# Transformer block with gated FFNs, dilated attention, Fourier mixing and layer norms

A Trainium2 kernel in Tile, and a series of changes to it. Each change is traced through the code, then its result is given.

The kernel runs a gated FFN, a mixer that joins dilated attention with a Fourier branch, and a second gated FFN, each followed by a residual sum and a layer norm. `Weights` loads weight pages on the sync queue and `split` turns each into a float32r high part (ScalarE) and low part (VectorE), so that a weight product is three terms summed in PSUM. The inputs of the FFNs and of the mixer are kept transposed in the `xt` pages that `transpose_split` writes through PSUM. SBUF pages share the 46 slots of tag `pg` and PSUM tiles the 8 banks of tag `ps`. Tile makes each reader wait for its writers, while `units`, `kb.pending` and the generator lanes fix the order in which the instructions are traced.

## The inputs

The reference program's inputs, by name, type and shape:

~~~text
x: float32 [1, 1024, 1024]
ln1_g: float32 [1, 1024]
ln1_b: float32 [1, 1024]
ffn1_w_gate: float32 [1, 1024, 2752]
ffn1_w_up: float32 [1, 1024, 2752]
ffn1_w_down: float32 [1, 2752, 1024]
w_in: float32 [1, 1024, 7168]
b_in: float32 [1, 7168]
rel_bias: float32 [32, 12]
w_proj_attn: float32 [1, 512, 1024]
w_proj_fourier: float32 [1, 512, 1024]
w_out: float32 [1, 1024, 1024]
ln2_g: float32 [1, 1024]
ln2_b: float32 [1, 1024]
ffn2_w_gate: float32 [1, 1024, 2752]
ffn2_w_up: float32 [1, 1024, 2752]
ffn2_w_down: float32 [1, 2752, 1024]
ln3_g: float32 [1, 1024]
ln3_b: float32 [1, 1024]
~~~

## The kernel

This version passes the check below.

~~~python
import math
from contextlib import ExitStack
import numpy as np
import concourse.bass as bass
import concourse.tile as tile
from concourse import mybir
from concourse._compat import with_exitstack
F32 = mybir.dt.float32
F32R = mybir.dt.float32r
AF = mybir.ActivationFunctionType
OP = mybir.AluOpType
AX = mybir.AxisListType
P = 128
S = 1024
D = 1024
KD = 8
FF = 2752
NFULL = FF // P
HEAD_DIM = 128
NH = 12
SLOTS = 4
QW = NH * HEAD_DIM
FW = 512
NUM_BUCKETS = 32
MAX_EXACT = 8
MAX_DISTANCE = 1024
NEG_INF = -1e30
LN_EPS = 1e-5
ALPHA = 2.0 ** 0.25
DILATIONS = (1, 4, 16)
HALFW = 64
NOFF = 2 * HALFW + 1
LINE = 512
MID = 256
NPG = 46
NS2 = 8
class Weights:
    def __init__(self, kb, ahead):
        self.kb, self.ahead = kb, ahead
        self.jobs, self.raw, self.parts = [], {}, {}
        self.n_raw = self.n_split = 0
    def add(self, *loads):
        self.jobs.append(loads)
        return len(self.jobs) - 1
    def advance(self, upto):
        upto = min(upto, len(self.jobs))
        while self.n_split < upto:
            while self.n_raw < min(self.n_split + self.ahead, len(self.jobs)):
                self._load()
            self._split()
        while self.n_raw < min(self.n_split + self.ahead - 1, len(self.jobs)):
            self._load()
    def _load(self):
        i = self.n_raw
        t = self.kb.page(f"wr{i}")
        for view, src in self.jobs[i]:
            self.kb.nc.sync.dma_start(view(t), src)
        self.raw[i] = t
        self.n_raw += 1
    def _split(self):
        i = self.n_split
        self.parts[i] = self.kb.split(self.raw.pop(i), f"w{i}")
        self.n_split += 1
    def take(self, i):
        return self.parts.pop(i)
class Builder:
    def __init__(self, ctx, tc):
        self.tc, self.nc = tc, tc.nc
        self.sb = ctx.enter_context(tc.tile_pool(name="sb", bufs=1))
        self.pp = ctx.enter_context(tc.tile_pool(name="pp", bufs=1, space=bass.MemoryType.PSUM))
        self.dr = ctx.enter_context(tc.tile_pool(name="dr", bufs=1, space=bass.MemoryType.DRAM))
        ctx.enter_context(tc.manual_schedule())
        self.lanes = [[], [], []]
        self.wait = [0, 0, 0]
        self.pending = []
        self.todo = []
    def page(self, name, dt=F32):
        return self.sb.tile([P, 1024], dt, name=name, tag="pg", bufs=NPG)
    def half(self, name, dt=F32):
        return self.sb.tile([P, 512], dt, name=name, tag="s2", bufs=NS2)
    def small(self, shape, name, dt=F32, bufs=1):
        return self.sb.tile(shape, dt, name=name, bufs=bufs)
    def bank(self, name):
        return self.pp.tile([P, 512], F32, name=name, tag="ps", bufs=8)
    def split(self, raw, name):
        nc = self.nc
        hi, lo = self.page(name + "h", F32R), self.page(name + "l", F32R)
        nc.scalar.activation(hi, raw, AF.Copy)
        nc.vector.tensor_sub(lo, raw, hi.bitcast(F32))
        return hi, lo
    def spawn(self, lane, gen):
        self.lanes[lane].append(gen)
    def tick(self):
        for i, lane in enumerate(self.lanes):
            if not lane:
                continue
            if self.wait[i] > 0:
                self.wait[i] -= 1
                continue
            try:
                self.wait[i] = (next(lane[0]) or 1) - 1
            except StopIteration:
                lane.pop(0)
    def drain(self):
        while any(self.lanes):
            self.tick()
    def flush_pending(self, n=None):
        k = len(self.pending) if n is None else n
        for _ in range(min(k, len(self.pending))):
            self.pending.pop(0)()
@with_exitstack
def kernel_body(
    ctx: ExitStack,
    tc: tile.TileContext,
    x, ln1_g, ln1_b, ffn1_w_gate, ffn1_w_up, ffn1_w_down, w_in, b_in, rel_bias,
    w_proj_attn, w_proj_fourier, w_out, ln2_g, ln2_b, ffn2_w_gate, ffn2_w_up,
    ffn2_w_down, ln3_g, ln3_b, c_onehot, c_chan, c_pos, out, stage=None,
):
    nc = tc.nc
    kb = Builder(ctx, tc)
    page, half, bank = kb.page, kb.half, kb.bank
    ws = Weights(kb, ahead=3)
    x, out = x[0], out[0]
    units = []
    def as_k(t, kd=KD):
        return t.rearrange("p (k n) -> p k n", k=kd)
    ident = kb.small([P, P], "ident")
    jp = kb.small([P, P], "jp", mybir.dt.int32)
    nc.gpsimd.iota(jp, pattern=[[1, P]], base=0, channel_multiplier=-1)
    nc.vector.tensor_scalar(ident, jp, 0.0, None, op0=OP.is_equal)
    eps = kb.small([P, 1], "eps")
    nc.vector.memset(eps, LN_EPS)
    def bcast_rows(src, n):
        return bass.AP(tensor=src.tensor, offset=src.offset, ap=[[0, P], [1, n]])
    def new_xt(name):
        return {"hi": {}, "lo": {}, "name": name}
    def xt_page(xt, kind, kk, hf):
        key = (kk, hf)
        if key not in xt[kind]:
            xt[kind][key] = page(f"{xt['name']}{kind}{kk}{hf}", F32R)
        return xt[kind][key].rearrange("p (k n) -> p k n", k=2)
    def xt_op(xt, kind, k, hf):
        return xt_page(xt, kind, k // 2, hf)[:, k % 2, :]
    def transpose_split(xt, m, src):
        hf, col = divmod(m, 4)
        cs = slice(col * P, (col + 1) * P)
        for q in range(2):
            ps = bank(f"tp{xt['name']}{m}{q}")
            pv = ps.rearrange("p (k n) -> p k n", k=4)
            for j in range(4):
                k = 4 * q + j
                nc.tensor.transpose(pv[:, j, :], src[:, k * P:(k + 1) * P], ident)
            for a in range(2):
                kk = 2 * q + a
                hi = xt_page(xt, "hi", kk, hf)[:, :, cs]
                lo = xt_page(xt, "lo", kk, hf)[:, :, cs]
                pa = pv[:, 2 * a:2 * a + 2, :]
                nc.scalar.activation(hi, pa, AF.Copy)
                nc.vector.tensor_sub(lo, pa, hi.bitcast(F32))
    TERMS = (("hi", "hi"), ("hi", "lo"), ("lo", "hi"))
    def mm_xt(w, xt, banks, halves=(0, 1), mid=None):
        wv = {"hi": as_k(w[0]), "lo": as_k(w[1])}
        for k in range(KD):
            for ti, (a, b) in enumerate(TERMS):
                for hf in halves:
                    nc.tensor.matmul(banks[hf], wv[a][:, k, :], xt_op(xt, b, k, hf),
                                     start=(k == 0 and ti == 0), stop=(k == KD - 1 and ti == 2))
            kb.tick()
            if k == 3 and mid is not None:
                mid()
    def mm_quarter(w, xt, banks, q):
        wv = {"hi": as_k(w[0]), "lo": as_k(w[1])}
        hf, qq = divmod(q, 2)
        cs = slice(qq * 256, (qq + 1) * 256)
        for k in range(KD):
            for ti, (a, b) in enumerate(TERMS):
                nc.tensor.matmul(banks[hf][:, cs], wv[a][:, k, :], xt_op(xt, b, k, hf)[:, cs],
                                 start=(k == 0 and ti == 0), stop=(k == KD - 1 and ti == 2), skip_group_check=True)
    def norm_stats(acc, banks, name):
        sums = kb.small([P, 4], "lnsum", bufs=4)
        for i in range(2):
            cs = slice(i * 512, (i + 1) * 512)
            nc.vector.scalar_tensor_tensor(acc[:, cs], banks[i], 1.0, acc[:, cs], op0=OP.mult, op1=OP.add,
                                           accum_out=sums[:, i:i + 1])
        nc.vector.tensor_scalar(sums[:, 2:3], sums[:, 0:1], sums[:, 1:2], -1.0 / D, op0=OP.add, op1=OP.mult)
        y = page(name)
        nc.scalar.activation(y, acc, AF.Square, bias=sums[:, 2:3], scale=1.0, accum_out=sums[:, 3:4])
        rs = kb.small([P, 1], "lnrs", bufs=4)
        nc.scalar.activation(rs, sums[:, 3:4], AF.Sqrt, bias=eps, scale=1.0 / D)
        return y, acc, sums[:, 2:3], rs
    def norm_apply(st, gt, bt, parts=1):
        y, acc, nmean, rs = st
        nc.vector.reciprocal(rs, rs)
        n = D // parts
        for i in range(parts):
            cs = slice(i * n, (i + 1) * n)
            nc.vector.scalar_tensor_tensor(y[:, cs], acc[:, cs], nmean, gt[:, cs], op0=OP.add, op1=OP.mult)
            nc.vector.scalar_tensor_tensor(y[:, cs], y[:, cs], rs, bt[:, cs], op0=OP.mult, op1=OP.add)
            yield y, cs
    def boundary(m, acc, banks, consts, name, done, xt):
        st = norm_stats(acc, banks, f"{name}{m}")
        def apply():
            for _ in norm_apply(st, *consts):
                pass
            done(m, st[0])
        kb.todo.append([apply, lambda: transpose_split(xt, m, st[0])])
        if m >= 1:
            kb.todo[m - 1][0]()
        if m >= 2:
            kb.todo[m - 2][1]()
        if m == 7:
            kb.pending += [kb.todo[7][0], kb.todo[6][1], kb.todo[7][1]]
            kb.todo = []
    def ln_consts(g, b, name):
        gt, bt = page(name + "g"), page(name + "b")
        nc.sync.dma_start(gt, bcast_rows(g, D))
        nc.sync.dma_start(bt, bcast_rows(b, D))
        return gt, bt
    def ffn_units(tag, get_xt, w_gate, w_up, w_down, get_acc, on_tile, before_last):
        w_gate, w_up, w_down = w_gate[0], w_up[0], w_down[0]
        NCH = NFULL + 1
        TAIL = FF - NFULL * P
        groups = [list(range(3 * i, 3 * i + 3)) for i in range(7)]
        groups[-1].append(NFULL)
        hid = {}
        accs = {}
        def cols(w, c):
            return w.rearrange("(k p) n -> p k n", p=P)[:, :, c * P:(c + 1) * P]
        def job_in(c):
            if c < NFULL:
                return [ws.add((as_k, cols(w, c))) for w in (w_gate, w_up)]
            r0 = NFULL * P
            src = [w.rearrange("(k p) n -> p k n", p=P)[:, :, r0:FF] for w in (w_gate, w_up)]
            return [ws.add((lambda t: as_k(t)[:, :, :TAIL], src[0]),
                           (lambda t: as_k(t)[:, :, TAIL:], src[1]))]
        def job_down(c):
            if c < NFULL:
                return ws.add((lambda t: t, w_down[c * P:(c + 1) * P, :]))
            return ws.add((lambda t: t[:TAIL], w_down[NFULL * P:FF, :]),
                          (lambda t: t[TAIL:], w_down[NFULL * P:FF, :]))
        def silu(c, banks):
            s = []
            for hf in range(2):
                t = half(f"s{tag}{c}{hf}")
                nc.scalar.activation(t, banks[hf], AF.Silu)
                s.append(t)
            return s
        def hidden(c, s, banks):
            hi, lo = page(f"hh{tag}{c}", F32R), page(f"hl{tag}{c}", F32R)
            for hf in range(2):
                cs = slice(hf * 512, (hf + 1) * 512)
                nc.vector.scalar_tensor_tensor(s[hf], s[hf], 0.5, banks[hf], op0=OP.mult, op1=OP.mult)
                nc.scalar.activation(hi[:, cs], s[hf], AF.Copy)
                nc.vector.tensor_sub(lo[:, cs], s[hf], hi[:, cs].bitcast(F32))
            hid[c] = (hi, lo)
        def gu_first(c, jobs):
            def run():
                xt = get_xt()
                g = [bank(f"g{tag}{c}{i}") for i in range(2)]
                u = [bank(f"u{tag}{c}{i}") for i in range(2)]
                w = [ws.take(j) for j in jobs]
                if tag == "a":
                    mm_quarter(w[0], xt, g, 0)
                    kb.flush_pending(2)
                    mm_quarter(w[0], xt, g, 1)
                    mm_quarter(w[1], xt, u, 0)
                    kb.flush_pending(2)
                    mm_quarter(w[1], xt, u, 1)
                    mm_quarter(w[0], xt, g, 2)
                    kb.flush_pending()
                    mm_quarter(w[0], xt, g, 3)
                else:
                    kb.flush_pending(1)
                    mm_xt(w[0], xt, g, (0,))
                    kb.flush_pending(1)
                    mm_xt(w[1], xt, u, (0,), kb.flush_pending)
                    mm_xt(w[0], xt, g, (1,))
                ws.advance(jobs[-1] + 2)
                s = silu(c, g)
                mm_xt(w[1], xt, u, (1,))
                hidden(c, s, u)
            return run
        state = {}
        def gate(c, j):
            def run():
                b = [bank(f"g{tag}{c}{i}") for i in range(2)]
                mm_xt(ws.take(j), get_xt(), b)
                state[c] = silu(c, b)
            return run
        def up(c, j):
            def run():
                b = [bank(f"u{tag}{c}{i}") for i in range(2)]
                mm_xt(ws.take(j), get_xt(), b)
                hidden(c, state.pop(c), b)
            return run
        def gu_tail(c, j):
            def run():
                b = [bank(f"g{tag}{c}{i}") for i in range(2)]
                mm_xt(ws.take(j), get_xt(), b)
                ht = page(f"ht{tag}", F32R)
                for hf in range(2):
                    cs = slice(hf * 512, (hf + 1) * 512)
                    s, u = half(f"ts{tag}{hf}"), half(f"tu{tag}{hf}")
                    nc.scalar.activation(s[:TAIL], b[hf][:TAIL], AF.Silu)
                    nc.scalar.activation(u[:TAIL], b[hf][TAIL:], AF.Copy)
                    nc.vector.scalar_tensor_tensor(s[:TAIL], s[:TAIL], 0.5, u[:TAIL],
                                                   op0=OP.mult, op1=OP.mult)
                    nc.scalar.activation(ht[:TAIL, cs], s[:TAIL], AF.Copy)
                    nc.vector.tensor_sub(ht[TAIL:, cs], s[:TAIL], ht[:TAIL, cs].bitcast(F32))
                hid[c] = ht
            return run
        def down(gi, jobs):
            chunks = groups[gi]
            last = gi == len(groups) - 1
            def run():
                if last:
                    before_last()
                wd = [ws.take(j) for j in jobs]
                for m in range(8):
                    ms = slice(m * P, (m + 1) * P)
                    b = [bank(f"d{tag}{gi}{m}{i}") for i in range(2)]
                    terms = []
                    for c, (wh, wl) in zip(chunks, wd):
                        if c < NFULL:
                            hh, hl = hid[c]
                            terms += [(hh[:, ms], wh), (hh[:, ms], wl), (hl[:, ms], wh)]
                        else:
                            terms += [(hid[c][:, ms], wh), (hid[c][:TAIL, ms], wl[:TAIL])]
                    for ti, (h, w) in enumerate(terms):
                        for i in range(2):
                            nc.tensor.matmul(b[i], h, w[:, i * 512:(i + 1) * 512],
                                             start=ti == 0, stop=ti == len(terms) - 1)
                    if gi == 0:
                        accs[m] = get_acc(m)
                    if last:
                        on_tile(m, accs.pop(m), b)
                        continue
                    for i in range(2):
                        a = accs[m][:, i * 512:(i + 1) * 512]
                        if gi == 0:
                            nc.vector.scalar_tensor_tensor(a, a, ALPHA, b[i], op0=OP.mult, op1=OP.add)
                        else:
                            nc.vector.tensor_add(a, a, b[i])
                for c in chunks:
                    hid.pop(c)
            return run
        order = []
        for gi, chunks in enumerate(groups):
            for n, c in enumerate(chunks):
                order.append(("gu", c))
                if gi and n == (0 if gi < len(groups) - 1 else len(chunks) - 1):
                    order.append(("d", gi - 1))
        order.append(("d", len(groups) - 1))
        for kind, i in order:
            if kind == "gu":
                jobs = job_in(i)
                if i == 0:
                    units.append((jobs, gu_first(i, jobs)))
                elif i == NFULL:
                    units.append((jobs, gu_tail(i, jobs[0])))
                else:
                    units.append((jobs[:1], gate(i, jobs[0])))
                    units.append((jobs[1:], up(i, jobs[1])))
            else:
                jobs = [job_down(c) for c in groups[i]]
                units.append((jobs, down(i, jobs)))
    xt1 = new_xt("x")
    x_nat = {}
    def load_x(m):
        t = page(f"x{m}")
        nc.sync.dma_start(t, x[m * P:(m + 1) * P, :])
        x_nat[m] = t
    LN = {}
    yt1 = new_xt("y")
    y_spill = kb.dr.tile([S, D], F32, name="y_spill")
    def ln1_done(m, y):
        if stage == "ln1":
            nc.gpsimd.dma_start(out[m * P:(m + 1) * P, :], y)
        nc.gpsimd.dma_start(y_spill[m * P:(m + 1) * P, :], y)
    def ln1_tile(m, acc, banks):
        boundary(m, acc, banks, LN[1], "y1_", ln1_done, yt1)
    ffn_units("a", lambda: xt1, ffn1_w_gate, ffn1_w_up, ffn1_w_down,
              lambda m: x_nat[m], ln1_tile,
              lambda: LN.__setitem__(1, ln_consts(ln1_g, ln1_b, "ln1")))
    w_in, b_in = w_in[0], b_in[0]
    w_pa, w_pf, w_out = w_proj_attn[0], w_proj_fourier[0], w_out[0]
    COL_Q, COL_K, COL_V = 0, QW, 2 * QW
    COL_U, COL_G = 3 * QW, 3 * QW + FW
    scale = HEAD_DIM ** -0.5
    b_cols = kb.small([P, 56], "b_cols")
    lines_d = kb.dr.tile([NH, 3, LINE], F32, name="lines_d")
    shear_d = [kb.dr.tile([P, LINE], F32, name=f"shear{h}") for h in range(NH)]
    def mixer_consts():
        raw = half("b_raw")[:56, :P]
        nc.gpsimd.dma_start(raw, b_in.rearrange("(j p) -> j p", p=P))
        ps = bank("b_ps")
        nc.tensor.transpose(ps[:, :56], raw, ident[:56, :56])
        nc.vector.tensor_copy(b_cols, ps[:, :56])
        rb = kb.small([NUM_BUCKETS, NH], "rb")
        oh = half("oh")[:NUM_BUCKETS, :3 * NOFF]
        nc.gpsimd.dma_start(rb, rel_bias)
        nc.gpsimd.dma_start(oh, c_onehot.rearrange("b g o -> b (g o)"))
        ps = bank("ln_ps")
        nc.tensor.matmul(ps[:NH, :3 * NOFF], rb, oh, start=True, stop=True)
        for g in range(3):
            line = half(f"line{g}")[:NH]
            nc.vector.memset(line, NEG_INF)
            nc.vector.tensor_copy(line[:, MID - HALFW:MID + HALFW + 1], ps[:NH, g * NOFF:(g + 1) * NOFF])
            nc.gpsimd.dma_start(lines_d[:, g, :], line)
        for h in range(NH):
            src = lines_d[h, h // SLOTS, :]
            nc.gpsimd.dma_start(shear_d[h], bass.AP(tensor=src.tensor, offset=src.offset, ap=[[0, P], [1, LINE]]))
    chan = kb.small([P, 2, P], "chan")
    pos_parts = {}
    def fourier_consts():
        nc.gpsimd.dma_start(chan, c_chan)
        for i in range(2):
            t = page(f"pos{i}")
            nc.gpsimd.dma_start(t.rearrange("p (q j k) -> p q j k", q=2, j=2),
                                c_pos[2 * i:2 * i + 2].rearrange("q (j p) k -> p q j k", p=P))
            pos_parts[i] = kb.split(t, f"posp{i}")
    def in_cols(col):
        return w_in.rearrange("(k p) n -> p k n", p=P)[:, :, col:col + P]
    def job_in(col):
        return ws.add((as_k, in_cols(col)))
    def bias_col(col):
        return b_cols[:, col // P:col // P + 1]
    four = {}
    def fourier_side(gi, u):
        e1, uf = page(f"ue{gi}"), page(f"uf{gi}")
        o1 = e1[:, 512:1024]
        rev = u[:, 1023:512:-1]
        nc.vector.tensor_add(e1[:, 1:512], u[:, 1:512], rev)
        nc.vector.tensor_sub(o1[:, 1:512], u[:, 1:512], rev)
        ev = kb.small([P, 4], "f_ev", bufs=2)
        nc.vector.tensor_reduce(ev[:, 2:4], u.rearrange("p (n two) -> p two n", two=2), AX.X, OP.add)
        nc.vector.tensor_sub(ev[:, 1:2], ev[:, 2:3], ev[:, 3:4])
        nc.vector.tensor_copy(ev[:, 0:1], e1[:, 256:257])
        a, b = slice(1, 256), slice(511, 256, -1)
        nc.vector.tensor_add(uf[:, 1:256], e1[:, a], e1[:, b])
        nc.vector.tensor_add(uf[:, 0:1], u[:, 0:1], u[:, 512:513])
        nc.vector.tensor_sub(uf[:, 257:512], e1[:, a], e1[:, b])
        nc.vector.tensor_sub(uf[:, 256:257], u[:, 0:1], u[:, 512:513])
        nc.vector.tensor_sub(uf[:, 513:768], o1[:, a], o1[:, b])
        nc.vector.memset(uf[:, 512:513], 0.0)
        nc.vector.tensor_add(uf[:, 769:1024], o1[:, a], o1[:, b])
        nc.vector.tensor_copy(uf[:, 768:769], o1[:, 256:257])
        yield 7
        se = kb.small([P, 4], "f_se", bufs=2)
        pse = bank(f"fse{gi}")
        nc.tensor.matmul(pse[:, 0:2], chan[:, 0, :], ev[:, 0:2], start=True, stop=True)
        nc.vector.tensor_copy(se[:, 0:2], pse[:, 0:2])
        nc.vector.tensor_scalar(se[:, 2:3], se[:, 0:1], -1.0, None, op0=OP.mult)
        parts = []
        for i in range(2):
            ps = bank(f"fc{gi}{i}")
            for j in range(4):
                nc.tensor.matmul(ps[:, j * P:(j + 1) * P], uf[:, i * 512 + j * P:i * 512 + (j + 1) * P],
                                 chan[:, i, :], start=True, stop=True, skip_group_check=True)
            hi, lo = half(f"fh{gi}{i}", F32R), half(f"fl{gi}{i}", F32R)
            nc.scalar.activation(hi, ps, AF.Copy)
            nc.vector.tensor_sub(lo, ps, hi.bitcast(F32))
            parts.append((hi, lo))
            yield 2
        acc = [bank(f"fp{gi}{i}") for i in range(2)]
        for i in range(2):
            hi, lo = parts[i]
            ph, pl = (t.rearrange("p (q j k) -> p q j k", q=2, j=2) for t in pos_parts[i])
            for q in range(2):
                for j in range(2):
                    js = slice((2 * q + j) * P, (2 * q + j + 1) * P)
                    for ti, (a, b) in enumerate(((hi, ph), (hi, pl), (lo, ph))):
                        nc.tensor.matmul(acc[i][:, q * 256:(q + 1) * 256], a[:, js], b[:, q, j, :],
                                         start=(j == 0 and ti == 0), stop=(j == 1 and ti == 2),
                                         skip_group_check=True)
            yield
        pc = half(f"fs{gi}")
        pv, av = (t[:, 0:256].rearrange("p (k two) -> p two k", two=2) for t in (pc, acc[0]))
        nc.scalar.activation(pv[:, 0, :], av[:, 0, :], AF.Identity, bias=se[:, 0:1], scale=1.0)
        nc.scalar.activation(pv[:, 1, :], av[:, 1, :], AF.Identity, bias=se[:, 2:3], scale=1.0)
        nc.scalar.activation(pc[:, 256:512], acc[0][:, 256:512], AF.Copy)
        f = page(f"four{gi}")
        nc.vector.tensor_sub(f[:, 0:512].rearrange("p (k two) -> p two k", two=2),
                             pc.rearrange("p (two k) -> p two k", two=2),
                             acc[1].rearrange("p (two k) -> p two k", two=2))
        nc.vector.tensor_add(f[:, 1022:512:-2], pc[:, 1:256], acc[1][:, 1:256])
        nc.vector.tensor_add(f[:, 1023:512:-2], pc[:, 256:512], acc[1][:, 256:512])
        nc.vector.tensor_copy(f[:, 512:513], se[:, 1:2])
        four[gi] = f
    def u_evac(gi, banks):
        u = page(f"u{gi}")
        for hf in range(2):
            nc.scalar.activation(u[:, hf * 512:(hf + 1) * 512], banks[hf], AF.Identity,
                                 bias=bias_col(COL_U + gi * P), scale=1.0)
        kb.spawn(0, fourier_side(gi, u))
    def u_pair_first(jobs):
        def run():
            w = [ws.take(j) for j in jobs]
            bk = [[bank(f"up{i}{hf}") for hf in range(2)] for i in range(2)]
            kb.flush_pending(1)
            mm_xt(w[0], yt1, bk[0], (0,))
            kb.flush_pending(1)
            mm_xt(w[1], yt1, bk[1], (0,), kb.flush_pending)
            ws.advance(jobs[-1] + 2)
            for i in range(2):
                mm_xt(w[i], yt1, bk[i], (1,))
                if i == 0:
                    fourier_consts()
                u_evac(i, bk[i])
        return run
    def u_unit(gi, j):
        def run():
            bk = [bank(f"up{gi}{hf}") for hf in range(2)]
            mm_xt(ws.take(j), yt1, bk)
            u_evac(gi, bk)
        return run
    split_cache = {}
    stats = {}
    pvs = {}
    stat_d = [kb.dr.tile([P, 48], F32, name=f"stat{h}") for h in range(SLOTS)]
    comb_d = [kb.dr.tile([3, S], F32, name=f"comb{h}") for h in range(SLOTS)]
    def load_bias(g, h):
        t = kb.sb.tile([P, 256], F32, name=f"bias{g}{h}", tag="bias", bufs=2)
        src = shear_d[g * SLOTS + h]
        def shear(dst, base, rows, w):
            nc.gpsimd.dma_start(dst, bass.AP(tensor=src.tensor, offset=src.offset + base,
                                             ap=[[LINE - 1, rows], [1, w]]))
        if g < 2:
            shear(t, MID - 64, P, 256)
        else:
            nc.gpsimd.memset(t[:, 0:P], NEG_INF)
            shear(t[0:64, 0:64], MID, 64, 64)
            shear(t[64:128, 64:128], MID, 64, 64)
        return t
    v_d = kb.dr.tile([S, QW], F32, name="v_spill")
    def v_unit(g, jobs):
        def run():
            w = [ws.take(j) for j in jobs]
            bt = half(f"vb{g}")
            src = b_in[COL_V + g * 512:COL_V + (g + 1) * 512]
            nc.gpsimd.dma_start(bt, bcast_rows(src, 512))
            for m in range(8):
                hf, mm = divmod(m, 4)
                ms = slice(mm * P, (mm + 1) * P)
                ps = bank(f"v{g}{m}")
                for k in range(KD):
                    wh, wl = (t.rearrange("p (k n) -> p k n", k=2)[:, k % 2, :] for t in w[k // 2])
                    xh, xl = (xt_op(yt1, kind, k, hf)[:, ms] for kind in ("hi", "lo"))
                    for ti, (a, b) in enumerate(((xh, wh), (xh, wl), (xl, wh))):
                        nc.tensor.matmul(ps, a, b, start=(k == 0 and ti == 0), stop=(k == KD - 1 and ti == 2))
                    if k % 2:
                        kb.tick()
                t = half(f"vs{g}{m}")
                nc.vector.tensor_add(t, ps, bt)
                nc.gpsimd.dma_start(v_d[m * P:(m + 1) * P, g * 512:(g + 1) * 512], t)
        return run
    def load_values(g, h):
        c0 = (g * SLOTS + h) * P
        def rows(dst, row0, p_step, n, n_step):
            ap = [[p_step * QW, dst.shape[0]], [n_step * QW, n], [1, P]]
            nc.sync.dma_start(dst, bass.AP(tensor=v_d.tensor, offset=v_d.offset + row0 * QW + c0, ap=ap))
        t = page(f"v{g}{h}")
        tv = as_k(t)
        vf = {}
        if g == 0:
            rows(tv[:, 0:7], 64, 1, 7, P)
            rows(tv[0:64, 7:8], S - 64, 1, 1, 1)
            rows(tv[64:128, 7:8], 0, 1, 1, 1)
            for i in range(7):
                vf[64 + P * i, P] = tv[:, i, :]
            vf[S - 64, 64], vf[0, 64] = tv[0:64, 7, :], tv[64:128, 7, :]
        elif g == 1:
            rows(tv[:, 0:4], 4 * 64, 4, 4, 1)
            rows(tv[0:64, 4:8], 4 * 192, 4, 4, 1)
            rows(tv[64:128, 4:8], 0, 4, 4, 1)
            for i in range(4):
                vf[256 * i + 64, P] = tv[:, i, :]
                vf[256 * i + 192, 64], vf[256 * i, 64] = tv[0:64, 4 + i, :], tv[64:128, 4 + i, :]
        else:
            for b in range(2):
                rows(tv[64 * b:64 * b + 64], b, 16, 8, 2)
            for i in range(8):
                vf[P * i, P] = tv[:, i, :]
        return vf
    def attn_side(g, h, q, k, vf, bias):
        if g == 0:
            stats[h] = kb.small([P, 24, 2], "stat", bufs=2)
        st = stats[h]
        if g == 0:
            steps = [[(i, P * i - 64, 256) for i in (a, a + 1)] for a in (1, 3, 5)]
            steps.append([(7, S - 192, 192), (0, 0, 192)])
        elif g == 1:
            steps = [[(2 * r + 1, 256 * r + 64, 192), (2 * r, 256 * r, 192)] for r in range(4)]
        else:
            steps = [[(i, P * i, P) for i in range(a, a + 4)] for a in (0, 4)]
        pv = page(f"pv{g}{h}")
        pvs[g, h] = pv
        col0 = 8 * g
        def scores(si, step):
            n, w = len(step), step[0][2]
            ps = bank(f"sc{g}{h}{si}")
            sv = ps[:, :n * w].rearrange("p (n w) -> p n w", n=n)
            for i, (qt, k0, _) in enumerate(step):
                nc.tensor.matmul(sv[:, i, :], q[:, qt * P:(qt + 1) * P], k[:, k0:k0 + w],
                                 start=True, stop=True, skip_group_check=True)
            pt = half(f"p{g}{h}{si}")
            p3 = pt[:, :n * w].rearrange("p (n w) -> p n w", n=n)
            if w == 256:
                bv = bias[:, None, 0:256].to_broadcast([P, 2, 256])
            elif w == 192:
                bv = bass.AP(tensor=bias.tensor, offset=bias.offset, ap=[list(bias.ap[0]), [64, 2], [1, 192]])
            else:
                bv = bias[:, None, 0:P].to_broadcast([P, n, P])
            nc.vector.scalar_tensor_tensor(p3, sv, scale, bv, op0=OP.mult, op1=OP.add)
            tiles = sorted(qt for qt, _, _ in step)
            c0, stepc = (col0 + tiles[0] // 2, 4) if g == 1 else (col0 + tiles[0], tiles[1] - tiles[0])
            cols = slice(c0, c0 + stepc * (n - 1) + 1, stepc)
            nc.vector.tensor_reduce(st[:, cols, 0], p3, AX.X, OP.max, negate=True)
            for i, (qt, _, _) in enumerate(step):
                c = c0 + i * stepc
                nc.scalar.activation(p3[:, i, :], p3[:, i, :], AF.Exp, bias=st[:, c, 0:1], scale=1.0,
                                     accum_out=st[:, c, 1:2])
            return p3
        def transp(si, step, p3):
            ps = bank(f"pt{g}{h}{si}")
            ptT = half(f"pT{g}{h}{si}")
            where = []
            flat = p3.rearrange("p n w -> p (n w)")
            (qa, ka, w), (qb, kb_, _) = step[0], step[1]
            if w == 192:
                cuts = [0, 256, 128]
                where = [(qa, ka, P, 0, 0), (qb, kb_ + 64, P, 0, 1), (qa, ka + P, 64, 0, 2), (qb, kb_, 64, 64, 2)]
            else:
                cuts = [0, P, 2 * P, 3 * P]
                where = [(qt, k0 + c, P, 0, i * (w // P) + c // P)
                         for i, (qt, k0, _) in enumerate(step) for c in range(0, w, P)]
            for sl, c in enumerate(cuts):
                nc.tensor.transpose(ps[:, sl * P:(sl + 1) * P], flat[:, c:c + P], ident)
            n = len(cuts) * P
            nc.scalar.activation(ptT[:, :n], ps[:, :n], AF.Copy)
            return ptT, where
        def values(si, step, ptT, where):
            n = len(step)
            tiles = sorted(qt for qt, _, _ in step)
            q0, q1 = tiles[0], tiles[1]
            split = step[0][2] == 192
            bk = [bank(f"pv{g}{h}{si}{i}") for i in range(2 if split else 1)]
            out_of = lambda at: bk[at][:, 0:P] if split else bk[0][:, at * P:(at + 1) * P]
            todo = where
            seen = set()
            for qt, kc, rows, r0, sl in todo:
                last = rows == 64 if split else sum(x[0] == qt for x in where) == 1 + (qt in seen)
                nc.tensor.matmul(out_of(tiles.index(qt)), vf[kc, rows], ptT[r0:r0 + rows, sl * P:(sl + 1) * P],
                                 start=qt not in seen, stop=last, skip_group_check=True)
                seen.add(qt)
            if split:
                for at, qt in enumerate(tiles):
                    if g == 0:
                        dst = pv[:, qt * P:(qt + 1) * P]
                    else:
                        dst = pv.rearrange("p (a r) -> p r a", r=4)[:, q0 // 2, at * P:(at + 1) * P]
                    nc.vector.tensor_copy(dst, out_of(at))
            elif g == 0:
                nc.vector.tensor_copy(pv[:, q0 * P:(q1 + 1) * P], bk[0][:, :2 * P])
            else:
                dst = pv.rearrange("p (a r) -> p r a", r=16)[:, 2 * q0:2 * q0 + 8, :]
                nc.vector.tensor_copy(dst, bk[0].rearrange("p (r a) -> p r a", a=64))
        sc, tr = {}, {}
        for i in range(len(steps) + 2):
            if i < len(steps):
                sc[i] = scores(i, steps[i])
            if 0 <= i - 1 < len(steps):
                tr[i - 1] = transp(i - 1, steps[i - 1], sc.pop(i - 1))
            if 0 <= i - 2 < len(steps):
                values(i - 2, steps[i - 2], *tr.pop(i - 2))
            yield 2
        yield 2
        if g == 2:
            kb.spawn(1, combine_side(h))
    def combine_side(h):
        st = stats.pop(h)
        sd = stat_d[h]
        nc.gpsimd.dma_start(sd, st.rearrange("p c a -> p (c a)"))
        T = kb.small([64, 3, 16, 2], "comb_t", bufs=2)
        def gather(dst, col, p0, ap):
            nc.gpsimd.dma_start(dst, bass.AP(tensor=sd.tensor, offset=sd.offset + 48 * p0 + 2 * col, ap=ap))
        for i in range(8):
            gather(T[8 * i:8 * i + 8, 0], {0: 7, 7: 0}.get(i, i), 0, [[16 * 48, 8], [48, 16], [1, 2]])
        for j in range(2):
            gather(T[32 * j:32 * j + 32, 1], 8 + 4 * (1 - j), 0, [[4 * 48, 32], [48, 4], [1, 8]])
        for b in range(2):
            gather(T[:, 2, b:16:2, :], 16, 64 * b, [[48, 64], [2, 8], [1, 2]])
        yield 16
        m = kb.small([64, 16], "comb_m", bufs=2)
        nc.vector.tensor_tensor(m, T[:, 0, :, 0], T[:, 1, :, 0], OP.min)
        nc.vector.tensor_tensor(m, m, T[:, 2, :, 0], OP.min)
        e = kb.small([64, 3, 16], "comb_e", bufs=2)
        nc.vector.tensor_sub(e, m[:, None, :].to_broadcast([64, 3, 16]), T[:, :, :, 0])
        nc.scalar.activation(e, e, AF.Exp)
        wt = kb.small([64, 3, 16], "comb_w", bufs=2)
        nc.vector.tensor_mul(wt, e, T[:, :, :, 1])
        z = kb.small([64, 16], "comb_z", bufs=2)
        nc.vector.tensor_add(z, wt[:, 0, :], wt[:, 1, :])
        nc.vector.tensor_add(z, z, wt[:, 2, :])
        nc.vector.reciprocal(z, z)
        nc.vector.tensor_mul(e, e, z[:, None, :].to_broadcast([64, 3, 16]))
        cd = comb_d[h]
        nc.gpsimd.dma_start(cd.rearrange("g (a f) -> a g f", f=16), e)
        yield 4
        for g in range(3):
            c = page(f"cb{g}{h}")
            src = cd[g, :]
            nc.gpsimd.dma_start(c, bass.AP(tensor=src.tensor, offset=src.offset, ap=[[0, P], [1, S]]))
            yield 5
            pv = pvs[g, h]
            nc.vector.tensor_mul(pv, pv, c)
        a = pvs.pop((0, h))
        nc.vector.tensor_add(a, a, pvs.pop((1, h)))
        nc.vector.tensor_add(a, a, pvs.pop((2, h)))
        yield
        split_cache["a", h] = kb.split(a, f"ap{h}")
    head = {}
    def order_view(t, g):
        return t if g == 0 else t.rearrange("p (r a) -> p r a", r=DILATIONS[g])
    def qkv_unit(g, h, which, col, j):
        def run():
            if which == 0:
                head["bias"] = load_bias(g, h)
                head["v"] = load_values(g, h)
            bk = [bank(f"qkv{g}{h}{which}{hf}") for hf in range(2)]
            mm_xt(ws.take(j), yt1, bk)
            t = page(f"t{'qkv'[which]}{g}{h}")
            for hf in range(2):
                if g == 0:
                    dst, src = t[:, hf * 512:(hf + 1) * 512], bk[hf]
                else:
                    n = 512 // DILATIONS[g]
                    dst = order_view(t, g)[:, :, hf * n:(hf + 1) * n]
                    src = bk[hf].rearrange("p (a r) -> p r a", r=DILATIONS[g])
                nc.scalar.activation(dst, src, AF.Identity, bias=bias_col(col), scale=1.0)
            head[which] = t
            if which == 1 and g == 1 and h == SLOTS - 1:
                kb.spawn(2, four_splits())
            if which == 1:
                kb.spawn(0, attn_side(g, h, head[0], head[1], head["v"], head["bias"]))
        return run
    proj = {}
    def proj_unit(name, c2, j):
        def run():
            wh, wl = ws.take(j)
            if name == "a":
                kb.drain()
            parts = [split_cache[name, k] for k in range(4)]
            wv = {"hi": as_k(wh, 4), "lo": as_k(wl, 4)}
            for cc in range(2):
                bk = [bank(f"pj{name}{c2}{cc}{hf}") for hf in range(2)]
                for k in range(4):
                    for ti, (a, b) in enumerate(TERMS):
                        src = parts[k][0 if b == "hi" else 1]
                        for hf in range(2):
                            nc.tensor.matmul(bk[hf], wv[a][:, k, cc * P:(cc + 1) * P],
                                             src[:, hf * 512:(hf + 1) * 512],
                                             start=(k == 0 and ti == 0), stop=(k == 3 and ti == 2))
                    kb.tick()
                t = page(f"pr{name}{c2}{cc}")
                nc.scalar.activation(t[:, 0:512], bk[0], AF.Copy)
                nc.vector.tensor_copy(t[:, 512:1024], bk[1])
                proj[name, 2 * c2 + cc] = t
        return run
    merged = {}
    def gate_unit(c, which, j):
        name = "af"[which]
        col = COL_G + which * D + c * P
        def run():
            bk = [bank(f"gt{name}{c}{hf}") for hf in range(2)]
            mm_xt(ws.take(j), yt1, bk)
            t = proj[name, c]
            for hf in range(2):
                s = half(f"gs{name}{c}{hf}")
                nc.scalar.activation(s, bk[hf], AF.Sigmoid, bias=bias_col(col), scale=1.0)
                cs = slice(hf * 512, (hf + 1) * 512)
                nc.vector.tensor_mul(t[:, cs], t[:, cs], s)
            if which == 0:
                a = proj.pop(("a", c))
                nc.vector.tensor_add(a, a, proj.pop(("f", c)))
                merged[c] = kb.split(a, f"mg{c}")
        return run
    y2 = {}
    yt2 = new_xt("z")
    acc2 = {}
    def ln2_done(m, y):
        y2[m] = y
        if stage == "ln2":
            nc.gpsimd.dma_start(out[m * P:(m + 1) * P, :], y)
    def w_out_unit(gi, jobs):
        ks = range(4 * gi, 4 * gi + 4)
        def run():
            if gi:
                LN[2] = ln_consts(ln2_g, ln2_b, "ln2")
            wo = {k: ws.take(j) for k, j in zip(ks, jobs)}
            for m in range(8):
                if gi == 0:
                    acc2[m] = page(f"ya{m}")
                    nc.gpsimd.dma_start(acc2[m], y_spill[m * P:(m + 1) * P, :])
                acc = acc2[m]
                ms = slice(m * P, (m + 1) * P)
                bk = [bank(f"wo{gi}{m}{i}") for i in range(2)]
                for k in ks:
                    for ti, (a, b) in enumerate(TERMS):
                        lhs = merged[k][0 if a == "hi" else 1][:, ms]
                        rhs = wo[k][0 if b == "hi" else 1]
                        for i in range(2):
                            nc.tensor.matmul(bk[i], lhs, rhs[:, i * 512:(i + 1) * 512],
                                             start=(k == ks[0] and ti == 0), stop=(k == ks[-1] and ti == 2))
                if gi == 0:
                    for i in range(2):
                        cs = slice(i * 512, (i + 1) * 512)
                        nc.vector.scalar_tensor_tensor(acc[:, cs], acc[:, cs], ALPHA, bk[i],
                                                       op0=OP.mult, op1=OP.add)
                    continue
                boundary(m, acc2.pop(m), bk, LN[2], "y2_", ln2_done, yt2)
            for k in ks:
                merged.pop(k)
        return run
    jobs = [job_in(COL_U + i * P) for i in range(2)]
    units.append((jobs, u_pair_first(jobs)))
    for i in (2, 3):
        j = job_in(COL_U + i * P)
        units.append(([j], u_unit(i, j)))
    for g in range(3):
        src = w_in.rearrange("(k p) n -> p k n", p=P)[:, :, COL_V + g * 512:COL_V + (g + 1) * 512]
        jobs = [ws.add((lambda t: t.rearrange("p (k n) -> p k n", k=2), src[:, 2 * i:2 * i + 2, :]))
                for i in range(4)]
        units.append((jobs, v_unit(g, jobs)))
    for h in range(SLOTS):
        for g in range(3):
            for which, base in enumerate((COL_Q, COL_K)):
                col = base + (g * SLOTS + h) * P
                j = job_in(col)
                units.append(([j], qkv_unit(g, h, which, col, j)))
    def four_splits():
        for i in range(4):
            split_cache["f", i] = kb.split(four[i], f"fp{i}")
            yield 2
    for which, (name, w) in ((1, ("f", w_pf)), (0, ("a", w_pa))):
        for c2 in range(4):
            j = ws.add((lambda t: as_k(t, 4), w.rearrange("(k p) n -> p k n", p=P)[:, :, c2 * 256:(c2 + 1) * 256]))
            units.append(([j], proj_unit(name, c2, j)))
        for c in range(8):
            j = job_in(COL_G + which * D + c * P)
            units.append(([j], gate_unit(c, which, j)))
    for gi in range(2):
        jobs = [ws.add((lambda t: t, w_out[k * P:(k + 1) * P, :])) for k in range(4 * gi, 4 * gi + 4)]
        units.append((jobs, w_out_unit(gi, jobs)))
    def ln3_tile(m, acc, banks):
        st = norm_stats(acc, banks, f"y3_{m}")
        def apply():
            for y, cs in norm_apply(st, *LN[3], parts=2 if m == 7 else 1):
                nc.sync.dma_start(out[m * P:(m + 1) * P, cs], y[:, cs])
        kb.todo.append(apply)
        if m >= 1:
            kb.todo[m - 1]()
        if m == 7:
            apply()
    if stage != "ln2":
        ffn_units("b", lambda: yt2, ffn2_w_gate, ffn2_w_up, ffn2_w_down,
                  lambda m: y2[m], ln3_tile,
                  lambda: LN.__setitem__(3, ln_consts(ln3_g, ln3_b, "ln3")))
    ws._load()
    for m in range(4):
        load_x(m)
    ws._load()
    for m in range(4, 8):
        load_x(m)
    junk = bank("warm")
    for i in range(30):
        nc.tensor.transpose(junk[:, :P], ident, ident)
    ws.advance(1)
    for m in range(2):
        transpose_split(xt1, m, x_nat[m])
    for m in range(2, 8):
        kb.pending.append(lambda m=m: transpose_split(xt1, m, x_nat[m]))
    for i, (jobs, run) in enumerate(units):
        if len(jobs) == 2:
            upto = jobs[-1] + 1
        else:
            upto = max(units[i + 1][0]) + 1 if i + 1 < len(units) else max(jobs) + 1
        ws.advance(upto)
        if i == 4:
            mixer_consts()
        run()
    kb.flush_pending()
    kb.drain()
def _bucket(rel):
    hb = NUM_BUCKETS // 2
    ret = (rel > 0).astype(np.int32) * hb
    n = np.abs(rel)
    nf = np.maximum(n, 1).astype(np.float32)
    large = MAX_EXACT + (np.log(nf / np.float32(MAX_EXACT)) / np.float32(math.log(MAX_DISTANCE / MAX_EXACT))
                         * np.float32(hb - MAX_EXACT)).astype(np.int32)
    return ret + np.where(n < MAX_EXACT, n, np.minimum(large, hb - 1))
def _consts():
    off = np.arange(-HALFW, HALFW + 1)
    onehot = np.zeros((NUM_BUCKETS, len(DILATIONS), NOFF), np.float32)
    for g, dil in enumerate(DILATIONS):
        onehot[_bucket(off * dil), g, np.arange(NOFF)] = 1.0
    i = np.arange(128)
    a = 2.0 * np.pi * ((i[:, None] * i[None, :]) % 128) / 128
    r = 1.0 / math.sqrt(1024 * 128)
    chan = np.stack([np.cos(a) * r, np.sin(a) * r], 1).astype(np.float32)
    n = np.arange(256)[:, None]
    j = np.arange(256)[None, :]
    even, odd = 2.0 * np.pi * ((2 * n * j) % 1024) / 1024, 2.0 * np.pi * ((n * (2 * j + 1)) % 1024) / 1024
    pos = np.stack([np.cos(even), np.cos(odd), np.sin(even), np.sin(odd)])
    pos[3, 0] = 1.0 - 2.0 * (np.arange(256) % 2)
    pos = pos.astype(np.float32)
    return {"c_onehot": onehot, "c_chan": chan, "c_pos": pos}
_INS = ["x", "ln1_g", "ln1_b", "ffn1_w_gate", "ffn1_w_up", "ffn1_w_down", "w_in", "b_in", "rel_bias",
        "w_proj_attn", "w_proj_fourier", "w_out", "ln2_g", "ln2_b", "ffn2_w_gate", "ffn2_w_up",
        "ffn2_w_down", "ln3_g", "ln3_b"]
STAGE = None
def kernel(**inputs):
    import concourse.bacc as _bacc
    from concourse.bass_utils import run_bass_kernel_spmd as _run
    nc = _bacc.Bacc("TRN2", target_bir_lowering=False, num_devices=1)
    arrays, args = {}, []
    every = dict(inputs)
    every.update(_consts())
    for name in _INS + ["c_onehot", "c_chan", "c_pos"]:
        a = np.ascontiguousarray(every[name])
        arrays[f"in_{name}_dram"] = a
        args.append(nc.dram_tensor(f"in_{name}_dram", a.shape, mybir.dt.from_np(a.dtype), kind="ExternalInput").ap())
    args.append(nc.dram_tensor("out_0_dram", (1, S, D), F32, kind="ExternalOutput").ap())
    with tile.TileContext(nc) as tc:
        kernel_body(tc, *args, stage=STAGE)
    r = _run(nc, [arrays], core_ids=[0])
    return r.results[0]["out_0_dram"]
~~~

## The check

Each version is built for the chip and then run in the instruction-level simulator with its race detector on. The run must end, and the outputs must be finite and agree with the reference within bounds. A version can fail by a data race (a PSUM bank conflict among them), a semaphore race, a deadlock, NaN or inf, wrong values, a read of memory that it has not written, or a refusal by the build. The simulator fills memory that was never written with NaN and refuses most reads of bytes that still belong to an earlier tile. Tile gives a tile its slot at its first write; tiles of one tag take their slots in the order in which the code first writes them, while other ready work may be reordered; a deadlock over slots is found when the kernel is built.

## Change 1, to the kernel above

This one passes the check and is taken as given; a later change starts from it.

~~~diff
--- before.py
+++ after.py
@@ -867,13 +867,13 @@
                   lambda m: y2[m], ln3_tile,
                   lambda: LN.__setitem__(3, ln_consts(ln3_g, ln3_b, "ln3")))
     ws._load()
-    for m in range(4):
+    for m in range(2):
         load_x(m)
     ws._load()
-    for m in range(4, 8):
+    for m in range(2, 8):
         load_x(m)
     junk = bank("warm")
-    for i in range(30):
+    for i in range(20):
         nc.tensor.transpose(junk[:, :P], ident, ident)
     ws.advance(1)
     for m in range(2):
~~~

## Change 2, on top of change 1

~~~diff
--- before.py
+++ after.py
@@ -260,15 +260,11 @@
                 u = [bank(f"u{tag}{c}{i}") for i in range(2)]
                 w = [ws.take(j) for j in jobs]
                 if tag == "a":
-                    mm_quarter(w[0], xt, g, 0)
-                    kb.flush_pending(2)
-                    mm_quarter(w[0], xt, g, 1)
-                    mm_quarter(w[1], xt, u, 0)
-                    kb.flush_pending(2)
-                    mm_quarter(w[1], xt, u, 1)
-                    mm_quarter(w[0], xt, g, 2)
-                    kb.flush_pending()
-                    mm_quarter(w[0], xt, g, 3)
+                    for q, more in ((0, 2), (1, 2), (2, 2), (3, 0)):
+                        mm_quarter(w[0], xt, g, q)
+                        kb.flush_pending(more)
+                        if q < 3:
+                            mm_quarter(w[1], xt, u, q)
                 else:
                     kb.flush_pending(1)
                     mm_xt(w[0], xt, g, (0,))
@@ -277,7 +273,10 @@
                     mm_xt(w[0], xt, g, (1,))
                 ws.advance(jobs[-1] + 2)
                 s = silu(c, g)
-                mm_xt(w[1], xt, u, (1,))
+                if tag == "a":
+                    mm_quarter(w[1], xt, u, 3)
+                else:
+                    mm_xt(w[1], xt, u, (1,))
                 hidden(c, s, u)
             return run
         state = {}
@@ -326,10 +325,12 @@
                             terms += [(hh[:, ms], wh), (hh[:, ms], wl), (hl[:, ms], wh)]
                         else:
                             terms += [(hid[c][:, ms], wh), (hid[c][:TAIL, ms], wl[:TAIL])]
-                    for ti, (h, w) in enumerate(terms):
-                        for i in range(2):
-                            nc.tensor.matmul(b[i], h, w[:, i * 512:(i + 1) * 512],
-                                             start=ti == 0, stop=ti == len(terms) - 1)
+                    by_half = last and m == 7
+                    for ti, i in (((t, i) for i in range(2) for t in range(len(terms))) if by_half else
+                                  ((t, i) for t in range(len(terms)) for i in range(2))):
+                        h, w = terms[ti]
+                        nc.tensor.matmul(b[i], h, w[:, i * 512:(i + 1) * 512],
+                                         start=ti == 0, stop=ti == len(terms) - 1)
                     if gi == 0:
                         accs[m] = get_acc(m)
                     if last:
~~~

The change interleaves gate and up quarters in the first unit of `ffn_units("a", ...)`, and makes the final `down` tile finish `b[0]` before starting `b[1]`. Two things are to be checked: whether the `kb.flush_pending(more)` calls trace the transposes of each quarter's `xt` columns before `mm_quarter` reads them, and whether every accumulation group in `g`, `u` and `b` keeps correct `start` and `stop` flags.

`transpose_split` places row tile m by `hf, col = divmod(m, 4)`, and `mm_quarter` reads 256 columns placed by `divmod(q, 2)`, so quarter q reads tiles 2q and 2q + 1. Tiles 0 and 1 are traced before the units, and `kb.pending` holds tiles 2 to 7 in order. The flush after gate quarter 0 traces tiles 2 and 3, after quarter 1 tiles 4 and 5, after quarter 2 tiles 6 and 7; `more` = 0 pops none. Every gate quarter follows its tiles, every up quarter follows the gate quarter of its q, and Tile makes the matmuls wait for the copies.

Two quarters share each bank of `g` and `u`, with 24 matmuls per quarter and `start` on the first. The Trainium skill's PSUM page states that such a start clears the bank's written bits and not its data. The earlier quarter has issued all 24 by then, so its sums stay. Up quarter 3 completes `u[1]` ahead of `hidden`. In the last `down` tile, 11 terms go to `b[0]`, then 11 to `b[1]`, each bank with its own `start` and `stop`.

Verdict: it passes the check.

Result: the version passed the check.

## Change 3, on top of change 2

~~~diff
--- before.py
+++ after.py
@@ -260,11 +260,15 @@
                 u = [bank(f"u{tag}{c}{i}") for i in range(2)]
                 w = [ws.take(j) for j in jobs]
                 if tag == "a":
-                    for q, more in ((0, 2), (1, 2), (2, 2), (3, 0)):
-                        mm_quarter(w[0], xt, g, q)
-                        kb.flush_pending(more)
-                        if q < 3:
-                            mm_quarter(w[1], xt, u, q)
+                    mm_quarter(w[0], xt, g, 0)
+                    kb.flush_pending(2)
+                    mm_quarter(w[0], xt, g, 1)
+                    mm_quarter(w[1], xt, u, 0)
+                    kb.flush_pending(2)
+                    mm_quarter(w[1], xt, u, 1)
+                    mm_quarter(w[0], xt, g, 2)
+                    kb.flush_pending()
+                    mm_quarter(w[0], xt, g, 3)
                 else:
                     kb.flush_pending(1)
                     mm_xt(w[0], xt, g, (0,))
~~~

The change replaces the quarter loop for tag `"a"` in `gu_first` with a written-out sequence of `mm_quarter` and `kb.flush_pending` calls, keeping the code after `silu`. Two things are to be checked: whether the `mm_quarter` calls together write every column of `g` and `u` that `silu` and `hidden` read, and whether each quarter's `xt` columns are transposed before its matmuls read them.

`g` gets quarters 0, 1, 2 and 3, so `silu(c, g)` reads two full banks. `u` gets `mm_quarter(w[1], xt, u, 0)` and `mm_quarter(w[1], xt, u, 1)`, which fill `u[0]`, and after `silu` the kept `mm_quarter(w[1], xt, u, 3)`. For q = 3, `hf, qq = divmod(q, 2)` gives 1 and 1, so this call writes columns 256 to 511 of `u[1]`. The calls on `u` are 0, 1 and 3; columns 0 to 255 of `u[1]` belong to quarter 2 and get no matmul.

The transposes are in order: tiles 0 and 1 precede the units, the two `kb.flush_pending(2)` calls trace tiles 2, 3 and 4, 5 ahead of quarters 1 and 2, and `kb.flush_pending()` traces 6 and 7 ahead of quarter 3.

`hidden(c, s, u)` at hf = 1 multiplies `s[hf]` by all 512 columns of `banks[hf]`, that is `u[1]`. That tile is first written after `junk`, 16 transpose banks, `g[0]`, `u[0]` and `g[1]`: the 21st in an eight-bank tag. Its left half still belongs to the bank's earlier tile, so the read is refused; a chip would multiply leftover values.

Verdict: it reads memory that it has not written, or goes out of bounds.

Result: the version read memory that it had not written, or went out of bounds.

~~~text
RuntimeError: Attempt to read data for psum tensor ua01_196 (id: 9) accessed memory that's potentially conflicting with
  - tpx51_340 (line 84, id: 17)
~~~

## Change 4, to the kernel above

~~~diff
--- before.py
+++ after.py
@@ -277,7 +277,10 @@
                     mm_xt(w[0], xt, g, (1,))
                 ws.advance(jobs[-1] + 2)
                 s = silu(c, g)
-                mm_xt(w[1], xt, u, (1,))
+                if tag == "a":
+                    mm_quarter(w[1], xt, u, 3)
+                else:
+                    mm_xt(w[1], xt, u, (1,))
                 hidden(c, s, u)
             return run
         state = {}
~~~

The change makes the last up-projection step of `gu_first`, for tag `"a"`, a call of `mm_quarter` on quarter 3 where `mm_xt` ran on half 1; tag `"b"` keeps `mm_xt`. Two things are to be checked: whether all columns of `u[0]` and `u[1]` are written before `hidden` reads them, and whether the `start` flags of quarters sharing a bank leave finished sums intact.

Before `silu`, the `"a"` branch runs `mm_quarter(w[1], xt, u, 0)` and `mm_quarter(w[1], xt, u, 1)`. With `hf, qq = divmod(q, 2)` and `cs = slice(qq * 256, (qq + 1) * 256)` they write columns 0 to 255 and 256 to 511 of `u[0]`. The new call has q = 3, so hf = 1 and qq = 1: its 24 matmuls write `banks[1][:, 256:512]`. Of the 512 columns of `u[1]`, 256 are written, where `mm_xt` on half 1 covered all of them.

Each quarter has `start` on its first matmul. The second quarter of a bank begins after the first has issued all 24, and the Trainium skill's PSUM page states that the start clears written bits and not data, so the sums in `u[0]`, `g[0]` and `g[1]` stay. `u[1]` holds a single group. The flags harm nothing.

`hidden(c, s, u)` at hf = 1 passes the whole of `banks[hf]` to `nc.vector.scalar_tensor_tensor`. Columns 0 to 255 of `u[1]` still belong to the tile that held this bank of tag `ps` before, so the read is refused; on a chip columns 512 to 767 of the pages `hi` and `lo` would be computed from leftover values.

Verdict: it reads memory that it has not written, or goes out of bounds.

Result: the version read memory that it had not written, or went out of bounds.

~~~text
RuntimeError: Attempt to read data for psum tensor ua01_206 (id: 9) accessed memory that's potentially conflicting with
  - tpx51_350 (line 84, id: 17)
~~~
